# A change to a kernel

A Trainium2 kernel in raw Bass. Each change is traced through the code before it is run; then its result is given, and at the end why.

## The inputs

From the reference program:

~~~python
D_MODEL = 1024
BATCH = 1
SEQ = 256
DEPTH = 2
N_MIXERS = 4
RMS_EPS = 1e-6
D_FF = ((8 * D_MODEL // 3 + 255) // 256) * 256
DA_HEAD_DIM = 64
DA_HEADS = D_MODEL // (2 * DA_HEAD_DIM)
DA_QBLOCK = 128
RT_HEADS = 4
RT_KEY_DIM = D_MODEL // RT_HEADS
RT_VAL_DIM = 2 * RT_KEY_DIM
RT_CHUNK = 128
SG_WIDTH = 3 * D_MODEL
SG_GROUPS = 8
SG_CHUNK = 128
LRU_WIDTH = ((4 * D_MODEL // 3 + 255) // 256) * 256
LRU_BLOCK = 128
LRU_BLOCKS = LRU_WIDTH // LRU_BLOCK
CONV_WIDTH = 4
RG_C = 8.0
DEPTH_2 = 1
CHUNK = 64
N_PAST_CHUNKS = 8
BAND = (N_PAST_CHUNKS + 1) * CHUNK
ATT_HEADS = 8
ATT_HEAD_DIM = 64
ATT_WIDTH = ATT_HEADS * ATT_HEAD_DIM
MAX_REL = 256
N_REL = 2 * MAX_REL + 1
DN_HEADS = 4
DN_HEAD_DIM = 128
DN_WIDTH = DN_HEADS * DN_HEAD_DIM
CONV_K = 4
D_FF_2 = 4 * D_MODEL
EPS = 1e-6
SPLITS = [ATT_WIDTH, 2 * ATT_WIDTH, 3 * ATT_WIDTH,
          3 * ATT_WIDTH + 3 * DN_WIDTH,
          3 * ATT_WIDTH + 4 * DN_WIDTH,
          3 * ATT_WIDTH + 4 * DN_WIDTH + DN_HEADS]
def setup_inputs(seed=0):
    out = dict(first_inputs(seed))
    for name, value in second_inputs(seed + 1).items():
        if name != "x":
            out[name + "_2"] = value
    return out
def setup_inputs(seed=0):
    import zlib
    import numpy as np
    out = dict(_drawn_inputs(seed))
    spreads = {}
    factors = {'ffn1_norm': 2.981,
     'ffn2_norm': 4.856,
     'da_q_gain': 2.907,
     'da_k_gain': 2.851,
     'da_subln': 3.195,
     'rt_subln': 32.218,
     'att_q_gain_2': 3.797,
     'att_k_gain_2': 3.771,
     'att_out_gain_2': 21.867,
     'dn_out_gain_2': 32.512,
     'rel_bias_2': 7.787,
     'dn_a_log_2': 5.125,
     'ffn_norm_gain_2': 8.0}
    for name, (base, spread) in spreads.items():
        noise = np.random.default_rng([zlib.crc32(name.encode()), seed]).standard_normal(out[name].shape)
        drawn = base * np.exp(spread * noise) if base else spread * noise
        out[name] = __import__('jax').numpy.asarray(drawn.astype(out[name].dtype))
    for name, factor in factors.items():
        out[name] = (out[name] * factor).astype(out[name].dtype)
    return out
~~~

## The kernel

This version passes the check below. Parts that the changes do not touch are left out, as marked.

~~~python
from contextlib import ExitStack
import numpy as np
import concourse.bass as bass
from concourse import mybir
ALU = mybir.AluOpType
ACT = mybir.ActivationFunctionType
AX_X = mybir.AxisListType.X
F32 = mybir.dt.float32
F32R = mybir.dt.float32r
P = 128
T = 256
D = 1024
KD = D // P
EPS = 1e-6
RING = 3
# ... lines 16 to 18 left out
DA_H, DA_DH = 8, 64
LAM_INIT = 0.8 - 0.6 * float(np.exp(-0.3 * 0))
RT_H, RT_DK, RT_DV = 4, 256, 512
AT_H, AT_DH, N_REL, MAX_REL = 8, 64, 513, 256
CHUNK = 64
DN_H, DN_D, CONV_K = 4, 128, 4
FF2 = 4096
FF2C = FF2 // 512
LEVELS = 6
MASKED = -1e30
# ... lines 29 to 36 stand in the diff
    table = np.zeros((P, C_END), np.float32)
# ... lines 38 to 47 stand in the diff
    gamma = 1.0 - 2.0 ** (-5.0 - np.arange(RT_H, dtype=np.float64))
    decay = np.where(dist[:, None, :] >= 0, gamma[None, :, None] ** np.maximum(dist, 0)[:, None, :], 0.0)
    return {
        "c_table": table,
        "c_flip": np.ascontiguousarray(table[:, C_IDENT:C_IDENT + P][:, ::-1]),
# ... lines 53 to 55 left out
def first_then_second_block(nc, A, out):
    ctx = ExitStack()
    with ctx:
# ... lines 59 to 66 left out
        xg = sb("xg", [P, 2, D])
# ... lines 68 to 73 left out
        square = hid[:, :, :].rearrange("p t n -> p (t n)")
# ... lines 75 to 78 left out
        table = sb("table", [P, C_END])
        room = sb("room", [P, 2 * 6144])
# ... lines 81 to 105 left out
        da_proj, at = carve(0, 2, 3072)
        prob, at = carve(at, 2, 2, 384)
        prob1, at = carve(at, 384)
        mixed, at = carve(at, 2, 384)
        mixT, at = carve(at, 384)
        head_out, at = carve(at, 2, P)
        da_lam, at = carve(at, 4, DA_DH)
        lam_prod, at = carve(at, 2, DA_DH)
        subln, at = carve(at, P)
        rt_q, at = carve(0, 2, D)
        rt_k, at = carve(at, 2, D)
        rt_v, at = carve(at, 2, RT_H * RT_DV)
        rt_g, at = carve(at, 2, RT_H * RT_DV)
# ... lines 119 to 127 left out
        mx_dn, at = carve(0, 3, 2, 512)
        mx_gate, at = carve(at, 2, 512)
        mx_att, at = carve(at, 3, 2, 512)
        free = at
        conv_in, at = carve(at, 12, CONV_K - 1 + T)
        conv_v, at = carve(at, 4, T)
        conv_out = [qT[:, 4:8, :], kT[:, 4:8, :], conv_v]
        dn_qhT, dn_khT = qT[:, 4:8, :], kT[:, 4:8, :]
# ... lines 136 to 140 left out
        def by_pair(ap):
            return ap.rearrange("p (u n) -> p u n", u=8)
        def flat(ap):
# ... lines 144 to 162 stand in the diff
        dn_gain = gains[:, 0, 640:768]
        conv_w = sb("conv_w", [P, CONV_K * 12])
        a_log = sb("a_log", [P, DN_H])
# ... lines 166 to 171 left out
        (ab, zz, ez, uu, ln, dd, gg, beta, dec, etail, edec, bed, dn_ss, dn_rstd, att_ss, att_rs) = (
# ... lines 173 to 179 left out
        bank = [ctx.enter_context(nc.psum_tensor(f"bank{i}", [P, 512], F32)) for i in range(8)]
        ident = table[:, C_IDENT:C_IDENT + P]
# ... lines 182 to 201 left out
        dve_chain = sem("dve_chain")
# ... lines 203 to 252 left out
        mx_rows = sem("mx_rows")
        mx_diff = sem("mx_diff")
        mx_exprow = sem("mx_exprow")
        mx_masked = sem("mx_masked")
# ... lines 257 to 272 left out
        mx_gram = sem("mx_gram")
        mx_attT = sem("mx_attT")
        mx_N0 = sem("mx_N0")
        mx_N0T = sem("mx_N0T")
        mx_inv0 = sem("mx_inv0")
        mx_MT = sem("mx_MT")
        mx_Y = sem("mx_Y")
        mx_Ysb = sem("mx_Ysb")
        mx_Z = sem("mx_Z")
        mx_inv = sem("mx_inv")
        mx_val = sem("mx_val")
        mx_valsb = sem("mx_valsb")
# ... lines 285 to 319 left out
        FFN_BLOCKS = 3 * FFC
# ... lines 321 to 338 left out
            return tensor[:, 4 * (q // 2):4 * (q // 2) + 4, (q % 2) * P:(q % 2) * P + P]
        def by_four(ap):
# ... lines 341 to 352 stand in the diff
            return ap.unsqueeze(2).to_broadcast([P, ap.shape[1], P])
        def used(eng, n, turns=0):
# ... lines 355 to 357 left out
        def _(sp):
            def claim(n, turns):
                sp.wait_ge(lo_ready, n + 1 + RING * turns)
            def load_in_pair(n, w, j, c, turns=0):
                claim(n, turns)
                rows = w.rearrange("(j k p) n -> j p k n", k=4, p=P)[j]
                dst = raw[:, n % RING, :].rearrange("p (k h n) -> p k h n", k=4, h=2)
# ... lines 365 to 367 left out
            def load_in(n, w, j, col, turns=0):
                claim(n, turns)
                rows = w.rearrange("(j k p) n -> j p k n", k=4, p=P)[j]
                dst = raw[:, n % RING, :].rearrange("p (k n) -> p k n", k=4)
# ... lines 372 to 384 left out
            def load_first_half(kh):
                rows = ffn_weights[0][0].rearrange("(j k p) n -> j p k n", k=4, p=P)[0]
                dst = raw[:, 0, :].rearrange("p (k h n) -> p k h n", k=4, h=2)
# ... lines 388 to 432 left out
            def load_mix():
                w = A["w_in_2"][0].rearrange("(k p) n -> p k n", p=P)
                sp.dma_start(tail_w[:, :, :], w[:, :, 3584:3592]).then_inc(mx_small, 16)
                for dst, src in ((a_log, A["dn_a_log_2"][0]), (dt_bias, A["dn_dt_bias_2"][0])):
                    sp.dma_start(dst[:, :], src.partition_broadcast(P)).then_inc(mx_small, 16)
# ... lines 438 to 471 left out
        def _(act):
# ... lines 473 to 706 left out
            def mix():
# ... lines 708 to 720 left out
                def silu(s):
                    act.wait_ge(mx_conv, 12 * s + 12)
                    act.activation(flat(conv_out[s]), flat(conv_out[s]), ACT.Silu).then_inc(mx_silu, 1)
# ... lines 724 to 728 left out
                def squares(s):
# ... lines 730 to 732 left out
                    act.activation(flat(sq8), flat(dn_tok[s]), ACT.Square).then_inc(mx_dnsq, 1)
# ... lines 734 to 742 left out
                def turned_probabilities(h):
# ... lines 744 to 746 left out
                    act.activation(probT, bank[2][:, 0:384], ACT.Copy).then_inc(mx_PT, 1)
# ... lines 748 to 762 left out
                dst = [mx_dn[:, m, :, :] for m in range(3)] + [mx_att[:, m, :, :] for m in range(3)] + [mx_gate]
                def read(m):
                    read_chunk(n0, 18, m, dst[m], ACT.Silu if m == 6 else ACT.Copy, mx_pair[m])
                for m in range(3):
                    split(n0 + 2 * m + 2)
                    split(n0 + 2 * m + 3)
                    if m == 0:
                        act.wait_ge(mx_small, MX_SMALL)
                        act.activation(tail_hi[:, :, :], tail_w[:, :, :], ACT.Copy).then_inc(mx_tail_hi, 1)
                    read(m)
                act.wait_ge(mx_tail, 1)
                act.activation(tail_row, bank[6][0:8, 0:T], ACT.Copy).then_inc(mx_tail_sb, 1)
# ... lines 775 to 780 left out
                act.activation(conv_w[:, :], bank[7][:, 0:48], ACT.Copy).then_inc(mx_convw, 1)
# ... lines 782 to 804 left out
                act.wait_ge(mx_dec, 1)
                act.activation(edec, dec, ACT.Exp).then_inc(mx_etail, 1)
# ... lines 807 to 813 stand in the diff
                split(n0 + 13)
                tokens(0)
# ... lines 816 to 821 left out
                for c in range(2):
                    act.wait_ge(mx_aT_psum, 2 * c + 1)
                    act.activation(flat(qT[:, 2 * c:2 * c + 2, :]), bank[2 - 2 * c][:, :], ACT.Copy, scale=att_gain[:, 0:1])\
                        .then_inc(mx_aq, 1)
                for s in range(2):
                    for t in range(2):
                        act.wait_ge(mx_back_psum, 2 * s + t + 1)
                        act.activation((dn_qhT, dn_khT)[s][:, :, t * P:t * P + P], by_four(bank[4 + s * 2 + t][:, :]),
                                       ACT.Copy).then_inc(mx_back, 1)
                probabilities(0)
# ... lines 832 to 840 stand in the diff
                    probabilities(n + 1)
                act.wait_ge(mx_val, 1)
                for b in range(2):
                    act.activation(flat(quarter(dn_val, b)), bank[4 + b][:, :], ACT.Copy).then_inc(mx_valsb, 1)
# ... lines 845 to 854 left out
                act.activation(square[:, 0:512], bank[4][:, :], ACT.Square).then_inc(mx_osq, 1)
                turned_output(0, 0)
                act.wait_ge(mx_O, 4)
                act.activation(square[:, 512:1024], bank[5][:, :], ACT.Square).then_inc(mx_osq, 1)
# ... lines 859 to 864 left out
            act.dma_start(ident, A["c_table"][:, C_IDENT:C_IDENT + P]).then_inc(table_full, 16)
# ... lines 866 to 869 left out
            act.dma_start(table[:, P:], A["c_table"][:, P:]).then_inc(table_full, 16)
# ... lines 871 to 887 left out
        def _(pool):
            chain = [0]
            def link(ins):
                chain[0] += 1
                ins.then_inc(pool_chain, 1)
                pool.wait_ge(pool_chain, chain[0])
# ... lines 894 to 897 left out
            def split(n):
                pool.wait_ge(lo_ready, RING + n)
                pool.wait_ge(hi_ready, n + 1)
                pool.tensor_tensor(w_lo[:, n % RING, :], raw[:, n % RING, :], w_hi[:, n % RING, :].bitcast(F32),
                                   ALU.subtract).then_inc(lo_ready, 1)
            def da():
# ... lines 904 to 911 left out
                def q_squares(half):
                    pool.wait_ge(proj_read, 6 + 2 * (3 * half + 1))
                    if half:
                        pool.wait_ge(qk_sumsq, 4)
                    for t in range(2):
                        q = da_proj[:, t, half * 512:half * 512 + 512]
                        pool.tensor_tensor(xg[:, t, 0:512], q, q, ALU.mult).then_inc(qk_square, 1)
# ... lines 919 to 959 left out
            def mix():
# ... lines 961 to 965 left out
                pool.memset(bias[0:CHUNK, :, 0:CHUNK], MASKED).then_inc(mx_bias, 1)
                pool.wait_ge(mx_bias, 17)
                def att_squares(s):
# ... lines 969 to 976 left out
                    link(pool.tensor_scalar(att_ss[:, at], att_ss[:, at], 1.0 / AT_DH, EPS, ALU.mult, ALU.add))
# ... lines 978 to 980 left out
                for s in range(2):
                    pool.wait_ge(mx_dnss, s + 1)
                    link(pool.tensor_scalar(dn_ss[:, s, :], dn_ss[:, s, :], EPS, None, ALU.add))
                    ins = pool.tensor_tensor(dn_rstd[:, s, :], dn_ss[:, s, :], neghalf[:, 0:8], ALU.pow)
                    if s == 0:
                        link(ins)
                        ins = pool.tensor_scalar(dn_rstd[:, 0, :], dn_rstd[:, 0, :], DN_D ** -0.5, None, ALU.mult)
                    ins.then_inc(mx_dnr, 1)
                pool.wait_ge(mx_back_psum, 4)
# ... lines 990 to 1003 stand in the diff
                                           .then_inc(mx_gate_gain, 1)
                pool.wait_ge(mx_aoss, 2)
                link(pool.tensor_scalar(meansq[:, :], head_ss[:, :], 1.0 / 512, EPS, ALU.mult, ALU.add))
                pool.tensor_tensor(head_rstd[:, :], meansq[:, :], neghalf[:, 0:2], ALU.pow).then_inc(mx_aor, 1)
                pool.wait_ge(mx_oss, 2)
                link(pool.tensor_scalar(dn_ss[:, 0, :], dn_ss[:, 0, :], 1.0 / DN_D, EPS, ALU.mult, ALU.add))
                pool.tensor_tensor(dn_rstd[:, 0, :], dn_ss[:, 0, :], neghalf[:, 0:8], ALU.pow).then_inc(mx_or, 1)
            link(pool.memset(neghalf[:, :], -0.5))
# ... lines 1012 to 1020 left out
        def _(dve):
            chain = [0]
            def link(ins):
                chain[0] += 1
                ins.then_inc(dve_chain, 1)
                dve.wait_ge(dve_chain, chain[0])
            def mark(ins):
                chain[0] += 1
                ins.then_inc(dve_chain, 1)
                return chain[0]
            def split(n, turns=0):
                dve.wait_ge(hi_ready, n + 1 + RING * turns)
                dve.tensor_tensor(w_lo[:, n % RING, :], raw[:, n % RING, :], w_hi[:, n % RING, :].bitcast(F32),
                                  ALU.subtract).then_inc(lo_ready, 1)
# ... lines 1035 to 1069 left out
            def norm(g, scale=None, n=None):
                def lo(q):
                    dve.wait_ge(xt_hi_ready, 4 * g + q + 1)
                    dve.tensor_tensor(turned(xT_lo, q), by_four(bank[4 + q][:, :]), turned(xT_hi, q).bitcast(F32),
                                      ALU.subtract).then_inc(xt_lo_ready, 1)
# ... lines 1075 to 1172 left out
                def maxima(i):
                    for m in range(2):
                        dve.wait_ge(scores_ready, 2 * i + m + 1)
                        if i >= 2 and m == 0:
                            dve.wait_ge(da_exp, 4 * (i - 1))
                        for b in range(2):
                            cols = slice(0, P) if b == 0 else slice(P, 384)
                            dve.tensor_reduce(neg_max[:, i % 2, 2 * m + b:2 * m + b + 1], bank[6 + m][:, cols],
                                              AX_X, ALU.max, negate=True).then_inc(da_max, 1)
# ... lines 1182 to 1275 left out
            def mix():
# ... lines 1277 to 1279 left out
                def log_decay():
# ... lines 1281 to 1283 left out
                    dve.reciprocal(beta, beta).then_inc(mx_beta, 1)
# ... lines 1285 to 1298 left out
                def convolve(s):
                    dve.wait_ge(mx_conv_in, s + 1)
                    dve.wait_ge(mx_conv_in2, s + 1)
                    for j in range(1, CONV_K):
                        for k in range(4):
# ... lines 1304 to 1308 left out
                            dst = conv_out[s][:, k, :]
                            dve.scalar_tensor_tensor(dst, conv_in[:, c, j:j + T], conv_w[:, 12 * j + c:12 * j + c + 1],
                                                     dst, ALU.mult, ALU.add).then_inc(mx_conv, 1)
# ... lines 1312 to 1315 left out
                def att_normalise(s):
                    dve.wait_ge(qk_rnorm, 8 + s + 1)
                    for t in range(2):
                        u = 2 * s + t
                        qk = mx_att[:, s, t, :].rearrange("p (g d) -> p g d", d=AT_DH)
                        dve.tensor_tensor(qk, qk, att_rs[:, 8 * u:8 * u + 8].unsqueeze(2).to_broadcast([P, 8, AT_DH]),
                                          ALU.mult).then_inc(qk_normed, 1)
# ... lines 1323 to 1333 stand in the diff
                        cols = slice(0, P) if b == 0 else slice(P, 384)
                        dve.tensor_reduce(att_max[:, i, b:b + 1], bank[i % 2][:, cols], AX_X, ALU.max, negate=True)\
                            .then_inc(mx_max, 1)
                def att_out(g):
                    dve.wait_ge(mx_P, 8 * g + 8)
                    link(dve.reciprocal(att_recip[:, :, 4 * g:4 * g + 4], att_sum[:, :, 4 * g:4 * g + 4]))
                    dve.wait_ge(mx_AV, 4 * g + 4)
                    for t in range(2):
                        dve.tensor_tensor(att_y[:, t, g * 256:g * 256 + 256].rearrange("p (g d) -> p g d", d=AT_DH),
                                          bank[3][:, :].rearrange("p (h t d) -> p t h d", h=4, t=2)[:, t],
                                          att_recip[:, t, 4 * g:4 * g + 4].unsqueeze(2).to_broadcast([P, 4, AT_DH]),
                                          ALU.mult).then_inc(mx_ao, 1)
                def recur(n):
                    t, r = n // 2, slice(n % 2 * CHUNK, n % 2 * CHUNK + CHUNK)
                    val = flat(quarter(dn_val, t))[r, :]
                    if n == 0:
                        dve.wait_ge(mx_valsb, 4)
                        dve.tensor_copy(dn_vnew[r, :], val).then_inc(mx_vnew, 1)
                    else:
# ... lines 1353 to 1355 left out
                        dve.tensor_tensor(dn_vnew[r, :], val, bank[6][r, :], ALU.subtract).then_inc(mx_vnew, 1)
# ... lines 1357 to 1389 left out
                dve.tensor_copy(dec, bank[6][:, 16:24]).then_inc(mx_dec, 1)
# ... lines 1391 to 1393 left out
                split(n0 + 12)
                dve.wait_ge(mx_dec, 1)
# ... lines 1396 to 1404 stand in the diff
                link(dve.tensor_tensor(bed, beta, edec, ALU.mult))
                att_sum_squares(2)
                att_sum_squares(3)
                dve.wait_ge(table_full, 32)
                dve.wait_ge(mx_exprow, 3)
# ... lines 1410 to 1418 stand in the diff
                for t in range(2):
                    dve.wait_ge(mx_tok_psum, 4 + t + 1)
                    dve.tensor_tensor(quarter(dn_vbeta, t), by_four(bank[4 + t][:, :]), wide(beta[:, 4 * t:4 * t + 4]), ALU.mult)\
# ... lines 1422 to 1427 left out
                for c in range(2):
                    dve.wait_ge(mx_aT_psum, 2 * c + 2)
                    dve.tensor_scalar(flat(kT[:, 2 * c:2 * c + 2, :]), bank[3 - 2 * c][:, :], att_gain[:, 1:2], None,
# ... lines 1431 to 1482 stand in the diff
                recur(2)
                dve.wait_ge(mx_aor, 1)
# ... lines 1485 to 1489 left out
                def turned_output(p, b):
                    for t in range(2):
                        dve.wait_ge(yT_hi, 8 + 2 * p + t + 1)
                        at = (slice(None), slice(4 * p, 4 * p + 4), slice(t * P, t * P + P))
                        dve.tensor_tensor(xT_lo[at], by_four(bank[b + t][:, :]), xT_hi[at].bitcast(F32), ALU.subtract)\
# ... lines 1495 to 1527 left out
        def _(pe):
# ... lines 1529 to 1534 left out
            def turn(g, q):
                pe.wait_ge(xg_ready, 4 * g + q + 1)
                for k in range(4):
                    at = (q // 2) * 512 + k * P
                    tr = pe.transpose(bank[4 + q][:, k * P:k * P + P], xg[:, q % 2, at:at + P], ident)
                tr.then_inc(xt_psum, 1)
            def in_block(n, j, banks, turns=0, norm=None, done=None):
# ... lines 1542 to 1546 left out
                for t in range(2):
# ... lines 1548 to 1557 left out
                    if j == 1 and t == 0:
                        mm.then_inc(done, 1)
                mm.then_inc(wt_used, 1)
# ... lines 1561 to 1792 left out
            def rt():
                n0, n1 = first["rt_in"], first["rt_out"]
                project(n0, 6, 4, 6)
                for m in range(6, 12):
                    h = m - 8
                    pe.wait_ge(proj_read, 6 + 2 * (6 + (m - 1 if m >= 8 else 3 + m - 5)))
                    for j in range(2):
                        in_block(n0 + 2 * m + j, j, 2 * rt_pair[m], done=proj_done)
                        if h < 0:
                            c = 2 * (m - 6) + j
                            for s, src in enumerate((rt_q, rt_k)):
                                if c:
                                    pe.wait_ge((qT_ready, kT_ready)[s], 4 + c)
                                for k in range(2):
                                    for t in range(2):
                                        at = (2 * c + k) * P
                                        tr = pe.transpose(bank[6 + s][:, k * T + t * P:k * T + t * P + P],
                                                          src[:, t, at:at + P], ident)
                                tr.then_inc(qk_turned, 1)
                        elif j == 0:
# ... lines 1813 to 1817 left out
                            for cols, keys, queries in ((slice(0, T), slice(0, P), slice(0, T)),
                                                        (slice(T, 384), slice(P, T), slice(P, T))):
                                for k in range(2):
                                    mm = pe.matmul(bank[6][:, cols], kT[:, 2 * h + k, keys], qT[:, 2 * h + k, queries],
                                                   start=k == 0, stop=k == 1)
                            mm.then_inc(scores_ready, 1)
# ... lines 1824 to 1833 left out
                def turn_y(h):
# ... lines 1835 to 1837 left out
                    for t in range(2):
                        for k in range(4):
                            at = h * 512 + k * P
                            tr = pe.transpose(bank[6 + t][:, k * P:k * P + P], rt_g[:, t, at:at + P], ident)
                        tr.then_inc(yT_psum, 1)
# ... lines 1843 to 1852 left out
            def mix():
                n0, n1 = first["mix_in"], first["mix_out"]
                def tail():
                    pe.wait_ge(mx_tail_lo, 1)
                    for k in range(KD):
                        mm = split_product(bank[6][0:8, 0:T], tail_hi[:, k, :], tail_lo[:, k, :], xT_hi[:, k, :],
                                           xT_lo[:, k, :], k == 0, k == KD - 1)
                    mm.then_inc(mx_tail, 1)
                    pe.wait_ge(mx_small, MX_SMALL)
                    pe.transpose(bank[7][:, 0:48], conv_row, ident[0:48, 0:48]).then_inc(mx_convw_psum, 1)
                def turn_conv(c):
                    for k in range(2):
                        for t in range(2):
                            at = (c % 2 * 2 + k) * P
                            tr = pe.transpose(bank[2 + c % 4][:, k * T + t * P:k * T + t * P + P],
                                              mx_dn[:, c // 2, t, at:at + P], ident)
                    tr.then_inc(mx_conv_psum, 1)
                def rows(src, b):
                    for u in range(8):
# ... lines 1872 to 1877 stand in the diff
                        for h in range(4):
                            tr = pe.transpose(bank[4 + s % 2 * 2 + t][:, h * P:h * P + P],
                                              conv_out[s][:, h, t * P:t * P + P], ident)
                        tr.then_inc(mx_tok_psum, 1)
                def turn_att(c):
                    for s in range(2):
                        for k in range(2):
                            for t in range(2):
                                at = (2 * c + k) * P
                                tr = pe.transpose(bank[2 - 2 * c + s][:, k * T + t * P:k * T + t * P + P],
                                                  mx_att[:, s, t, at:at + P], ident)
                        tr.then_inc(mx_aT_psum, 1)
                def pair_scores(p):
                    if p:
                        pe.wait_ge(mx_P, 4 * p)
                    rows = [slice(m * AT_DH, (m + 1) * AT_DH) for m in range(2)]
# ... lines 1894 to 1901 left out
                def values(h):
# ... lines 1903 to 1905 left out
                    for b in range(3):
                        tr = pe.transpose(bank[2][:, b * P:b * P + P], prob_a[:, h % 2, b * P:b * P + P], ident)
                    tr.then_inc(mx_PT_psum, 1)
                def values_2(h):
                    pe.wait_ge(mx_PT, h + 1)
                    if h == 4:
                        pe.wait_ge(mx_ao, 2)
                    v = mx_att[:, 2, :, h * AT_DH:h * AT_DH + AT_DH]
                    o = [bank[3][:, h % 4 * P + t * AT_DH:h % 4 * P + (t + 1) * AT_DH] for t in range(2)]
                    pe.matmul(o[0], probT[:, 0:P], v[:, 0, :], start=True, stop=True)
                    pe.matmul(o[1], probT[:, P:T], v[:, 0, :], start=True, stop=False)
                    pe.matmul(o[1], probT[:, T:384], v[:, 1, :], start=False, stop=True).then_inc(mx_AV, 1)
                def recur(n):
                    t, r = n // 2, slice(n % 2 * CHUNK, n % 2 * CHUNK + CHUNK)
# ... lines 1920 to 1926 stand in the diff
                        pe.wait_ge(mx_valsb, 4)
                        pe.wait_ge(mx_qd, 1)
                    pe.wait_ge(mx_vnew, n + 1)
                    if n < 3:
                        for h in range(4):
                            mm = pe.matmul(bank[7][:, h * P:h * P + P], dn_ktail[r, 4 * t + h, :],
                                           dn_vnew[r, h * P:h * P + P], start=True, stop=True)
                        mm.then_inc(mx_SU, 1)
                    tok = slice(t * P + n % 2 * CHUNK, t * P + n % 2 * CHUNK + CHUNK)
                    if n:
                        for h in range(4):
                            at = slice(h * P, h * P + P)
                            pe.matmul(bank[4 + t][r, at], dn_qhT[:, h, tok], dn_state[(n - 1) % 2][:, at],
# ... lines 1940 to 1946 stand in the diff
                    for t in range(2):
                        for k in range(4):
                            tr = pe.transpose(bank[b + t][:, k * P:k * P + P], src[:, t, k * P:k * P + P], ident)
                        tr.then_inc(yT_psum, 1)
                for m in range(7):
                    for j in range(2):
# ... lines 1953 to 1956 left out
                        elif m == 3:
                            pe.wait_ge(proj_read, 6 + 2 * (18 + 3))
                            pe.wait_ge(mx_tail_sb, 1)
                            for t in range(2):
                                tr = pe.transpose(bank[6][:, t * 8:t * 8 + 8], tail_row[:, t * P:t * P + P], ident[0:8, 0:8])
                            tr.then_inc(mx_tail, 1)
# ... lines 1963 to 1969 left out
                        elif m == 4:
                            pe.wait_ge(mx_g, 1)
                            pe.wait_ge(table_full, 32)
                            pe.matmul(bank[6][:, 16:24], cum, gg, start=True, stop=True).then_inc(mx_cum, 1)
                        elif m == 5 and j == 0:
                            pe.wait_ge(mx_dec, 1)
                            pe.matmul(bank[6][:, 24:32], last_row, dec, start=True, stop=True).then_inc(mx_last, 1)
# ... lines 1977 to 1983 stand in the diff
                        elif m == 6 and j == 0:
                            pe.wait_ge(mx_last_diff, 1)
                            pe.wait_ge(mx_convw, 1)
                            to_tokens(1)
                        elif m == 6:
                            pe.wait_ge(mx_tok, 2)
# ... lines 1990 to 1996 stand in the diff
                pe.wait_ge(mx_tok, 4)
                pe.wait_ge(mx_vbeta, 2)
                for s in range(2):
                    pe.wait_ge(mx_dnn, s + 1)
                    for t in range(2):
                        for h in range(4):
                            tr = pe.transpose(bank[4 + s * 2 + t][:, h * P:h * P + P], dn_tok[s][:, 4 * t + h, :], ident)
                        tr.then_inc(mx_back_psum, 1)
                pe.wait_ge(mx_bias, 17)
                pe.wait_ge(mx_aq, 2)
# ... lines 2007 to 2057 stand in the diff
                recur(0)
                values_2(6)
                values(7)
                recur(1)
                values_2(7)
# ... lines 2063 to 2112 left out
~~~

## The check

Each version is built for the chip and then run in the instruction-level simulator with its race detector on. The run must end, and the outputs must be finite and agree with the reference within bounds. A version can fail by a data race, a semaphore race, a deadlock, NaN or inf, wrong values, a read of memory that it has not written, or a refusal by the build. The simulator fills memory that was never written with NaN and refuses most reads of bytes that still belong to an earlier tile.

## Change 1, to the kernel above

~~~diff
--- before.py
+++ after.py
@@ -29,8 +29,10 @@
 C_IDENT = 0
 C_CUM = C_IDENT + P
 C_LAST = C_CUM + P
-C_LEVEL = C_LAST + P
-C_END = C_LEVEL + LEVELS * P
+C_OWN_IDENT = C_LAST + P
+C_OWN_CUM = C_OWN_IDENT + CHUNK
+C_LEVEL = C_OWN_CUM + CHUNK
+C_END = C_LEVEL + LEVELS * CHUNK
 def constants():
     j = np.arange(P)[:, None]
     i = np.arange(P)[None, :]
@@ -38,10 +40,13 @@
     table[:, C_IDENT:C_IDENT + P] = i == j
     table[:, C_CUM:C_CUM + P] = (j <= i) & (j // CHUNK == i // CHUNK)
     table[:, C_LAST:C_LAST + P] = j == (i // CHUNK) * CHUNK + CHUNK - 1
+    jc, ic = j % CHUNK, i[:, :CHUNK]
+    table[:, C_OWN_IDENT:C_OWN_IDENT + CHUNK] = ic == jc
+    table[:, C_OWN_CUM:C_OWN_CUM + CHUNK] = jc <= ic
     for n in range(LEVELS):
         half = 1 << n
-        table[:, C_LEVEL + n * P:C_LEVEL + (n + 1) * P] = (
-            (j // (2 * half) == i // (2 * half)) & (j // half % 2 == 0) & (i // half % 2 == 1))
+        table[:, C_LEVEL + n * CHUNK:C_LEVEL + (n + 1) * CHUNK] = (
+            (jc // (2 * half) == ic // (2 * half)) & (jc // half % 2 == 0) & (ic // half % 2 == 1))
     dist = np.arange(T)[None, :] - j
     slopes = 2.0 ** (-8.0 * np.arange(1, DA_H + 1) / DA_H)
     alibi = np.where(dist[:, None, :] >= 0, -slopes[None, :, None] * dist[:, None, :], MASKED)
@@ -144,19 +149,20 @@
             return ap.rearrange("p a b -> p (a b)")
         dn_tok = [by_pair(room[:, s * 1024:s * 1024 + 1024]) for s in range(3)]
         dn_kbe, dn_ktail, dn_vbeta = dn_tok
-        dn_AT = by_pair(room[:, free:free + 1024])
-        dn_attT = by_pair(room[:, free + 1024:free + 2048])
-        dn_X = by_pair(room[:, free + 2048:free + 3072])
-        dn_XT = by_pair(flat(conv_v))
-        dn_LT = by_pair(xg[:, 0, :])
+        dn_AT = by_pair(room[:, free:free + 512])
+        dn_attT = by_pair(room[:, free + 1024:free + 1536])
+        dn_X = by_pair(room[:, free + 2048:free + 2560])
+        dn_XT = by_pair(flat(conv_v)[:, 0:512])
+        dn_LT = by_pair(xg[:, 0, 0:512])
         dn_exprow = by_pair(xg[:, 1, :])
-        dn_Y = by_pair(flat(dn_khT))
-        dn_val = dn_AT
-        dn_kcT = dn_X
+        dn_Y = by_pair(flat(dn_khT)[:, 0:512])
+        dn_val = by_pair(room[:, free:free + 1024])
+        dn_kcT = [by_pair(room[:, free + 2048 + c * 512:free + 2560 + c * 512]) for c in range(2)]
         dn_state, dn_vnew = [xg[:, 0, 0:512], flat(kT[:, 4:6, :])], xg[:, 0, 512:1024]
         dn_y = room[:, 0:1024].rearrange("p (t n) -> p t n", t=2)
         sq8 = by_pair(square)
-        dn_MT = sq8
+        dn_MT = [by_pair(square[:, 0:512]), by_pair(square[:, 512:1024])]
+        halves = [slice(0, CHUNK), slice(CHUNK, P)]
         att_y = mx_att[:, 0, :, :]
         out_gain = gains[:, 0, 0:512]
         conv_row = gains[0:CONV_K * 12, 0, 512:640]
@@ -341,12 +347,12 @@
             return ap.rearrange("p (k n) -> p k n", k=4)
         last_out = [first[a] + b - 1 for a, b in PHASES
                     if a not in ("da_in", "rt_in", "mix_in")]
-        level = [table[:, C_LEVEL + n * P:C_LEVEL + n * P + P].unsqueeze(1).to_broadcast([P, 8, P])
+        level = [table[:, C_LEVEL + n * CHUNK:C_LEVEL + n * CHUNK + CHUNK].unsqueeze(1).to_broadcast([P, 8, CHUNK])
                  for n in range(LEVELS)]
         cum = table[:, C_CUM:C_CUM + P]
         last_row = table[:, C_LAST:C_LAST + P]
-        sum_mask = cum.unsqueeze(1).to_broadcast([P, 8, P])
-        two_idents = ident.unsqueeze(1).to_broadcast([P, 4, P])
+        sum_mask = table[:, C_OWN_CUM:C_OWN_CUM + CHUNK].unsqueeze(1).to_broadcast([P, 8, CHUNK])
+        own_idents = table[:, C_OWN_IDENT:C_OWN_IDENT + CHUNK].unsqueeze(1).to_broadcast([P, 8, CHUNK])
         def quarter(ap, b):
             return ap[:, 4 * b:4 * b + 4, :]
         def wide(ap):
@@ -807,7 +813,7 @@
                 act.wait_ge(mx_last_diff, 1)
                 act.activation(etail, etail, ACT.Exp).then_inc(mx_etail, 1)
                 act.wait_ge(mx_rows, 1)
-                act.wait_ge(mx_diff, 8)
+                act.wait_ge(mx_diff, 1)
                 for b in range(2):
                     act.activation(flat(quarter(dn_exprow, b)), bank[4 + b][:, :], ACT.Exp).then_inc(mx_exprow, 1)
                 act.activation(flat(dn_LT), flat(dn_LT), ACT.Exp).then_inc(mx_exprow, 1)
@@ -832,9 +838,8 @@
                 turned_probabilities(0)
                 probabilities(1)
                 for n in range(1, LEVELS):
-                    for b in range(2):
-                        act.wait_ge(mx_Y, 2 * (n - 1) + b + 1)
-                        act.activation(flat(quarter(dn_Y, b)), bank[4 + b][:, :], ACT.Copy).then_inc(mx_Ysb, 1)
+                    act.wait_ge(mx_Y, n)
+                    act.activation(flat(dn_Y), bank[4][:, :], ACT.Copy).then_inc(mx_Ysb, 1)
                     if n <= 3:
                         split(n1 + n - 1)
                     turned_probabilities(n)
@@ -990,14 +995,14 @@
                 pool.tensor_tensor(dn_kbe, dn_tok[1], wide(bed), ALU.mult).then_inc(mx_ktail, 1)
                 pool.wait_ge(mx_ktail, 1)
                 pool.tensor_tensor(dn_ktail, dn_tok[1], wide(etail), ALU.mult).then_inc(mx_ktail, 1)
-                pool.wait_ge(mx_MT, 4)
+                pool.wait_ge(mx_MT, 2)
                 pool.tensor_tensor(dn_qhT[:, :, 0:P], dn_qhT[:, :, 0:P], quarter(dn_exprow, 0), ALU.mult)\
                     .then_inc(mx_ktail, 1)
-                pool.wait_ge(mx_MT, 6)
+                pool.wait_ge(mx_MT, 3)
                 pool.tensor_tensor(dn_qhT[:, :, P:T], dn_qhT[:, :, P:T], quarter(dn_exprow, 1), ALU.mult)\
                     .then_inc(mx_qd, 1)
                 pool.wait_ge(proj_read, 6 + 2 * 25)
-                pool.wait_ge(mx_MT, 8)
+                pool.wait_ge(mx_MT, 4)
                 for t in range(2):
                     pool.tensor_tensor(by_four(mx_gate[:, t, :]), by_four(mx_gate[:, t, :]),
                                        dn_gain[:, :].unsqueeze(1).to_broadcast([P, 4, P]), ALU.mult)\
@@ -1323,11 +1328,10 @@
                 def sum_squares(s):
                     dve.wait_ge(mx_dnsq, s + 1)
                     dve.tensor_reduce(dn_ss[:, s, :], sq8, AX_X, ALU.add).then_inc(mx_dnss, 1)
-                def level_mask(n, b):
-                    if n > 1:
-                        dve.wait_ge(mx_Y, 2 * (n - 2) + b + 1)
-                    dve.tensor_tensor(quarter(dn_MT, b), quarter(dn_AT, b), level[n][:, 4 * b:4 * b + 4, :], ALU.mult)\
-                        .then_inc(mx_MT, 1)
+                def level_mask(n):
+                    if n > 2:
+                        dve.wait_ge(mx_Y, n - 2)
+                    dve.tensor_tensor(dn_MT[n % 2], dn_AT, level[n], ALU.mult).then_inc(mx_MT, 1)
                 def maxima(i):
                     dve.wait_ge(mx_S, i + 1)
                     for b in range(2):
@@ -1396,9 +1400,13 @@
                 dve.wait_ge(mx_last, 1)
                 dve.tensor_tensor(etail, bank[6][:, 24:32], dec, ALU.subtract).then_inc(mx_last_diff, 1)
                 dve.wait_ge(mx_rows, 1)
-                for u in range(8):
-                    dve.tensor_scalar(dn_LT[:, u, :], bank[4 + u // 4][:, u % 4 * P:u % 4 * P + P], dec[:, u:u + 1], 0.0,
-                                      ALU.subtract, ALU.min).then_inc(mx_diff, 1)
+                for b in range(2):
+                    for r in halves:
+                        last = dve.tensor_tensor(quarter(dn_LT, b)[r], by_four(bank[4 + b][:, :])[r, :, r],
+                                                 dec[r, 4 * b:4 * b + 4].unsqueeze(2).to_broadcast([CHUNK, 4, CHUNK]),
+                                                 ALU.subtract)
+                link(last)
+                dve.tensor_scalar(flat(dn_LT), flat(dn_LT), 0.0, None, ALU.min).then_inc(mx_diff, 1)
                 convolve(2)
                 split(n0 + 13)
                 dve.wait_ge(mx_etail, 2)
@@ -1410,9 +1418,7 @@
                 link(dve.tensor_tensor(dn_LT, dn_LT, sum_mask, ALU.mult))
                 dve.wait_ge(mx_rows, 2)
                 dve.wait_ge(mx_conv, 36)
-                for b in range(2):
-                    dve.tensor_tensor(flat(quarter(dn_AT, b)), flat(quarter(dn_LT, b)), bank[2 + b][:, :], ALU.mult)\
-                        .then_inc(mx_masked, 1)
+                dve.tensor_tensor(flat(dn_AT), flat(dn_LT), bank[2][:, :], ALU.mult).then_inc(mx_masked, 1)
                 sum_squares(0)
                 att_normalise(0)
                 att_normalise(1)
@@ -1431,52 +1437,36 @@
                                       ALU.mult).then_inc(mx_ak, 1)
                 maxima(0)
                 maxima(1)
-                dve.wait_ge(mx_masked, 2)
-                gram = []
-                for b in range(2):
-                    dve.wait_ge(mx_gram, b + 1)
-                    gram.append(mark(dve.tensor_tensor(flat(quarter(dn_AT, b)), flat(quarter(dn_AT, b)), bank[4 + b][:, :],
-                                                       ALU.mult)))
-                for b in range(2):
-                    dve.wait_ge(dve_chain, gram[b])
-                    dve.tensor_tensor(quarter(dn_X, b), quarter(dn_AT, b), level[0][:, 4 * b:4 * b + 4, :], ALU.mult)\
-                        .then_inc(mx_N0, 1)
-                first_XT = []
-                for b in range(2):
-                    dve.wait_ge(mx_N0, b + 1)
-                    first_XT.append(mark(dve.tensor_tensor(quarter(dn_XT, b), two_idents, quarter(dn_X, b), ALU.subtract)))
-                for b in range(2):
-                    dve.wait_ge(mx_N0T, b + 1)
-                    dve.wait_ge(dve_chain, first_XT[b])
-                    dve.tensor_tensor(quarter(dn_X, b), two_idents, by_four(bank[4 + b][:, :]), ALU.subtract)\
-                        .then_inc(mx_inv0, 1)
-                    level_mask(1, b)
-                for b in range(2):
-                    dve.wait_ge(mx_gram, 3 + b)
-                    dve.tensor_tensor(flat(quarter(dn_attT, b)), flat(quarter(dn_LT, b)), bank[6 + b][:, :], ALU.mult)\
-                        .then_inc(mx_attT, 1)
+                dve.wait_ge(mx_masked, 1)
+                dve.wait_ge(mx_gram, 1)
+                link(dve.tensor_tensor(flat(dn_AT), flat(dn_AT), bank[4][:, :], ALU.mult))
+                dve.tensor_tensor(dn_X, dn_AT, level[0], ALU.mult).then_inc(mx_N0, 1)
+                dve.wait_ge(mx_N0, 1)
+                link(dve.tensor_tensor(dn_XT, own_idents, dn_X, ALU.subtract))
+                dve.wait_ge(mx_N0T, 1)
+                dve.tensor_tensor(dn_X, own_idents, by_pair(bank[5][:, :]), ALU.subtract).then_inc(mx_inv0, 1)
+                level_mask(1)
+                dve.wait_ge(mx_gram, 2)
+                dve.tensor_tensor(flat(dn_attT), flat(dn_LT), bank[7][:, :], ALU.mult).then_inc(mx_attT, 1)
                 for n in range(1, LEVELS):
                     if n + 1 < LEVELS:
-                        for b in range(2):
-                            level_mask(n + 1, b)
+                        level_mask(n + 1)
                     if n == 4:
                         att_out(0)
                     elif n > 1:
                         split(n1 + min(n - 2, 2))
-                    for b in range(2):
-                        dve.wait_ge(mx_Z, 2 * (n - 1) + b + 1)
-                        if n > 1:
-                            dve.wait_ge(mx_inv, 4 * (n - 2) + 2 * b + 2)
-                        for dst, src in ((dn_X, bank[4 + b]), (dn_XT, bank[6 + b]))[n // (LEVELS - 1):]:
-                            dve.tensor_tensor(flat(quarter(dst, b)), flat(quarter(dst, b)), src[:, :], ALU.subtract)\
-                                .then_inc(mx_inv, 1)
-                        if b == 0:
-                            maxima(n + 1)
+                    for z, (dst, src) in enumerate(((dn_X, bank[5]), (dn_XT, bank[6]))):
+                        if z or n + 1 < LEVELS:
+                            dve.wait_ge(mx_Z, min(2 * n - 1 + z, 2 * LEVELS - 3))
+                            if n > 1:
+                                dve.wait_ge(mx_inv, 2 * n - 3 + z)
+                            dve.tensor_tensor(flat(dst), flat(dst), src[:, :], ALU.subtract).then_inc(mx_inv, 1)
+                    maxima(n + 1)
                 maxima(7)
                 dve.wait_ge(mx_val, 1)
-                dve.wait_ge(mx_inv, 4 * (LEVELS - 2) + 2)
+                dve.wait_ge(mx_inv, 2 * LEVELS - 3)
                 for b in range(2):
-                    dve.tensor_copy(flat(quarter(dn_kcT, b)), bank[6 + b][:, :]).then_inc(mx_valsb, 1)
+                    dve.tensor_copy(flat(dn_kcT[b]), bank[6 + b][:, :]).then_inc(mx_valsb, 1)
                 recur(0)
                 recur(1)
                 att_out(1)
@@ -1872,6 +1862,18 @@
                         mm = pe.matmul(bank[b + u // 4][:, u % 4 * P:u % 4 * P + P],
                                        src[:, u:u + 1].to_broadcast([P, P]), ident, start=True, stop=True)
                     mm.then_inc(mx_rows, 1)
+                def own_rows(src, b):
+                    for u in range(8):
+                        for r in halves:
+                            mm = pe.matmul(bank[b][r, u * CHUNK:u * CHUNK + CHUNK], src[:, u:u + 1].to_broadcast([P, CHUNK]),
+                                           ident[:, r], start=True, stop=True)
+                    mm.then_inc(mx_rows, 1)
+                def by_chunk(dst, lhsT, rhs):
+                    for u in range(8):
+                        for r in halves:
+                            mm = pe.matmul(dst[r, u * CHUNK:u * CHUNK + CHUNK], lhsT[r, u, :], rhs[r, u, :],
+                                           start=True, stop=True)
+                    return mm
                 def to_tokens(s):
                     pe.wait_ge(mx_silu, s + 1)
                     for t in range(2):
@@ -1920,7 +1922,7 @@
                     if n:
                         pe.wait_ge(mx_state, 4 * (n - 1) + 1)
                         for h in range(4):
-                            mm = pe.matmul(bank[6][r, h * P:h * P + P], dn_kcT[:, 4 * t + h, r],
+                            mm = pe.matmul(bank[6][r, h * P:h * P + P], dn_kcT[n % 2][:, 4 * t + h, :],
                                            dn_state[(n - 1) % 2][:, h * P:h * P + P], start=True, stop=True)
                         mm.then_inc(mx_KS, 1)
                     else:
@@ -1940,7 +1942,7 @@
                                       start=h == 0, stop=False)
                     for h in range(4):
                         at = slice(h * P, h * P + P)
-                        mm = pe.matmul(bank[4 + t][r, at], dn_attT[r, 4 * t + h, r], dn_vnew[r, at],
+                        mm = pe.matmul(bank[4 + t][r, at], dn_attT[r, 4 * t + h, :], dn_vnew[r, at],
                                        start=n == 0, stop=n == 0 or h == 3)
                     mm.then_inc(mx_O, 1)
                 def turn_output(p, src, b):
@@ -1977,7 +1979,7 @@
                             pe.wait_ge(mx_conv_in, 3)
                             pe.wait_ge(mx_conv_in2, 3)
                             rows(dec, 4)
-                            rows(beta, 2)
+                            own_rows(beta, 2)
                         elif m == 5:
                             pe.wait_ge(mx_exprow, 2)
                             to_tokens(0)
@@ -1990,7 +1992,7 @@
                             to_tokens(2)
                         in_block(n0 + 2 * m + j, j, mx_pair[m] * 2, norm=6 if m == 0 else None, done=proj_done)
                 pe.wait_ge(qk_normed, 12)
-                pe.wait_ge(mx_masked, 2)
+                pe.wait_ge(mx_masked, 1)
                 turn_att(0)
                 pe.wait_ge(proj_read, 6 + 2 * 25)
                 turn_att(1)
@@ -2007,51 +2009,48 @@
                 pe.wait_ge(mx_ak, 2)
                 pair_scores(0)
                 pe.wait_ge(mx_back, 4)
-                for b, rhs in ((4, dn_khT), (6, dn_qhT)):
+                for b, rhs in ((4, dn_khT), (7, dn_qhT)):
                     for u in range(8):
-                        tok = slice(u // 4 * P, u // 4 * P + P)
-                        mm = pe.matmul(bank[b + u // 4][:, u % 4 * P:u % 4 * P + P], dn_khT[:, u % 4, tok],
-                                       rhs[:, u % 4, tok], start=True, stop=True)
-                        if u % 4 == 3:
-                            mm.then_inc(mx_gram, 1)
-                for b in range(2):
-                    pe.wait_ge(mx_N0, b + 1)
-                    for u in range(4):
-                        tr = pe.transpose(bank[4 + b][:, u * P:u * P + P], dn_X[:, 4 * b + u, :], ident)
-                    tr.then_inc(mx_N0T, 1)
+                        for r in halves:
+                            tok = slice(u // 4 * P + r.start, u // 4 * P + r.stop)
+                            mm = pe.matmul(bank[b][r, u * CHUNK:u * CHUNK + CHUNK], dn_khT[:, u % 4, tok],
+                                           rhs[:, u % 4, tok], start=True, stop=True)
+                    mm.then_inc(mx_gram, 1)
+                pe.wait_ge(mx_N0, 1)
+                for u in range(8):
+                    for r in halves:
+                        mm = pe.matmul(bank[5][r, u * CHUNK:u * CHUNK + CHUNK], dn_X[r, u, :], ident[r, r],
+                                       start=True, stop=True)
+                mm.then_inc(mx_N0T, 1)
                 values(0)
                 for n in range(1, LEVELS):
-                    for b in range(2):
-                        pe.wait_ge(mx_MT, 2 * (n - 1) + b + 1)
-                        if n == 1:
-                            pe.wait_ge(mx_inv0, b + 1)
-                        else:
-                            pe.wait_ge(mx_inv, 4 * (n - 2) + 2 * b + 2)
-                        for u in range(4 * b, 4 * b + 4):
-                            mm = pe.matmul(bank[4 + b][:, u % 4 * P:u % 4 * P + P], dn_MT[:, u, :], dn_X[:, u, :],
-                                           start=True, stop=True)
-                        mm.then_inc(mx_Y, 1)
-                        if b == 0:
-                            values_2(n - 1)
+                    pe.wait_ge(mx_MT, n)
+                    if n == 1:
+                        pe.wait_ge(mx_inv0, 1)
+                    else:
+                        pe.wait_ge(mx_inv, 2 * n - 3)
+                    by_chunk(bank[4], dn_MT[n % 2], dn_X).then_inc(mx_Y, 1)
+                    values_2(n - 1)
                     if n % 2:
                         pair_scores((n + 1) // 2)
-                    for b in range(2):
-                        pe.wait_ge(mx_Ysb, 2 * (n - 1) + b + 1)
-                        if n == 1:
-                            pe.wait_ge(mx_attT, b + 1)
-                        for u in range(4 * b, 4 * b + 4):
-                            at = slice(u % 4 * P, u % 4 * P + P)
-                            if n < LEVELS - 1:
-                                pe.matmul(bank[4 + b][:, at], dn_XT[:, u, :], dn_Y[:, u, :], start=True, stop=True)
-                            mm = pe.matmul(bank[6 + b][:, at], dn_Y[:, u, :], dn_XT[:, u, :], start=True, stop=True)
-                        mm.then_inc(mx_Z, 1)
+                    pe.wait_ge(mx_Ysb, n)
+                    if n > 1:
+                        pe.wait_ge(mx_inv, 2 * n - 2)
+                    if n + 1 < LEVELS:
+                        by_chunk(bank[5], dn_XT, dn_Y).then_inc(mx_Z, 1)
+                    by_chunk(bank[6], dn_Y, dn_XT).then_inc(mx_Z, 1)
                     values(n)
-                pe.wait_ge(mx_inv, 4 * (LEVELS - 2) + 2)
+                pe.wait_ge(mx_inv, 2 * LEVELS - 3)
                 pe.wait_ge(mx_ktail, 2)
+                pe.wait_ge(mx_attT, 1)
                 for u in range(8):
-                    at = slice(u % 4 * P, u % 4 * P + P)
-                    pe.matmul(bank[4 + u // 4][:, at], dn_XT[:, u, :], dn_vbeta[:, u, :], start=True, stop=True)
-                    mm = pe.matmul(bank[6 + u // 4][:, at], dn_kbe[:, u, :], dn_XT[:, u, :], start=True, stop=True)
+                    for r in halves:
+                        pe.matmul(bank[4 + u // 4][r, u % 4 * P:u % 4 * P + P], dn_XT[r, u, :], dn_vbeta[r, u, :],
+                                  start=True, stop=True)
+                for u in range(8):
+                    for c, r in enumerate(halves):
+                        mm = pe.matmul(bank[6 + c][:, u * CHUNK:u * CHUNK + CHUNK], dn_kbe[r, u, :], dn_XT[r, u, :],
+                                       start=True, stop=True)
                 mm.then_inc(mx_val, 1)
                 values_2(5)
                 values(6)
~~~

### Trace

1. Hunks in order.
 - Constants: adds `C_OWN_IDENT` and `C_OWN_CUM`; the level masks become 64 wide. `C_END` goes from 1152 to 896.
 - Views: AT, attT, X, XT, LT, Y and each `dn_MT` are now `[P, 8, 64]`. `dn_kcT` is two such tiles, `dn_val` keeps 1024 columns, and `halves` is new.
 - Masks: `level`, `sum_mask`, `own_idents`.
 - ACT: `mx_diff` 8→1; one Y copy per level from bank 4.
 - Pool: `mx_MT` waits 4/6/8→2/3/4.
 - DVE: `level_mask(n)`, LT by halves, `mx_masked` 1, the inverse loop, `dn_kcT` copies.
 - PE: `own_rows` (bank 2), `by_chunk`, grams in banks 4 and 7, N0T in 5, Y in 4, Z in 5 and 6, val in 4 to 7.

2. Constants. `jc` is [128,1] and `ic` is [1,64], so each mask is [128,64]. Partition p stands for token p mod 64 of its own chunk, and every old mask was block diagonal over chunks, so nothing is lost. `table[:, P:]` still loads everything after ident in one DMA, and DVE waits `table_full` 32 before its first mask.

3. LT. `rows(dec, 4)` puts dec[n,u] into columns of banks 4 and 5. `by_four(bank[4 + b])[r, :, r]` is [64,4,64]; the output `quarter(dn_LT, b)[r]` and the broadcast dec have the same shape. There is one PSUM input and one SBUF input, both starting at partition 0 or 64, which is legal.
 Does `link(last)` cover the first three writes before `dve.tensor_scalar(flat(dn_LT), ...)`? The Trainium skill's TensorE page states that ACT and DVE queues are strict FIFO, and the increment fires on the last one's completion. The wait therefore follows all four.
 `mx_diff` then reaches 1, and ACT waits 1 before reading banks 4 and 5 and before exponentiating LT in place. That also keeps the two readers of those banks apart.

4. Beta. `own_rows` writes bank 2 at [r, 64u:64u+64] with K=128, M=64: out[m,n] = beta[r.start+n,u]. Sixteen matmuls fill all 128 partitions by 512 columns. `start=True` clears bits only, and nothing accumulates. DVE reads bank 2 after `mx_rows` 2, then `mx_masked` becomes 1. The PE wait before `turn_att` and the DVE wait are both lowered to 1. Bank 3 is simply no longer used here.

5. Overlaps in room and xg. AT, attT and X start at free, free+1024 and free+2048, inside conv_in's 3108 columns. The first write of AT follows `mx_conv` 36. XT lies in conv_v, which `to_tokens(2)` reads; DVE writes XT after `mx_gram` 1, later on PE.
 Y lies in khT columns 0:512. ACT writes it after `mx_Y` 1, which follows both grams in PE order. `dn_val` covers AT, whose last reader is `level_mask(5)`; PE waits `mx_MT` 5 long before `mx_val`.
 kcT covers X plus free+2560 to free+3072; PE's last X read is Y of n=5, before `mx_val`. vnew at xg columns 512:1024 no longer overlaps LT, and state[0] still does; LT's last reader is DVE's attT product, and DVE waits `mx_SU` 1 before that write, which PE sends after its `mx_attT` 1 wait.

6. Grams and first inverse. PE waits `mx_back` 4, so ACT has emptied banks 4 to 7. Bank 4 receives K·K and bank 7 receives K·Q, one `mx_gram` each. DVE: wait 1, AT product with link, X, `mx_N0`, wait, XT with link. N0T as `matmul(bank[5][r], dn_X[r,u,:], ident[r,r])` gives X[n,m], a per-chunk transpose. `dn_X` is overwritten after `mx_N0T` 1, when PE has read it. attT takes bank 7 after `mx_gram` 2.
 Could bank 7 be rewritten too early? PE next writes it in the val phase, after `pe.wait_ge(mx_attT, 1)`.

7. Row tiles sharing a bank. In `by_chunk`, r=0:64 uses row tile 0 and output quadrants 0 and 1; r=64:128 uses row tile 64 and quadrants 2 and 3. The PSUM page carries a broad warning about different row tiles in one bank, while its measured collision is per bank and quadrant. These pairs never share a quadrant. The kc products do cover all 128 partitions from both row tiles, but `bank[6 + c]` separates them by bank. Val in banks 4 and 5 again splits by quadrant.

8. Counts in the inverse loop. Z: two increments for n=1..4, one for n=5, total 9. inv: also 9.
 - n=1: PE waits MT 1 and inv0 1, then Y into bank 4; bank 4's gram reader finished before `mx_N0`. ACT copies at Y 1, and PE waits Ysb 1. Z goes to 5 (its N0T reader precedes inv0) and 6. DVE waits Z 1, then 2.
 - n=3: PE waits inv 3 (X of n=2 done, bank 5 free) for Y, then inv 4 (XT done, bank 6 free) for Z. DVE waits Z 5 and inv 3, then Z 6 and inv 4: each matches its own previous write.
 - n=5: PE waits inv 7, then 8; Z writes only bank 6. DVE skips z=0 and waits min(10,9)=9 and inv 8. The final waits, 2·6−3=9, are met.
 X updates after Z 2n−1 cannot disturb Z, which reads only XT and Y.

9. MT double buffer. n=1 uses half 1, n=2 half 0. `level_mask(3)` waits Y 1, 4 waits Y 2, 5 waits Y 3: each is the previous PE reader of that half. Earlier sq8 reads are DVE's own `sum_squares`. On Pool, `mx_MT` 2 comes after DVE waited `mx_gram` 2, so qhT is scaled after the gram read it; 3 and 4 are reached.

10. Circular waits? `maxima(n+1)` now follows both Z updates. For n=1 it needs scores of `pair_scores(1)`, issued before Z 1. `pair_scores(2)` at n=3 needs P 8, from `probabilities(3)` at ACT's n=2, after DVE's n=2 maxima. `att_out(0)` at n=4 needs AV 4, from `values_2(3)` after Y 4, which needs only MT 4 and inv 5, both earlier on DVE. DVE splits at n=2,3,5 follow ACT splits at n=1,2,3. No cycle appears.

11. Val and recur. val = XT[r].T @ vbeta[r]; kcT[c] = kbe[r].T @ XT[r], [128,64] per u. `mx_valsb` is 2+2=4. recur reads `dn_kcT[n % 2][:, 4 * t + h, :]`, M=64, and `dn_attT[r, 4 * t + h, :]`, both matching the chunk. Before the val phase, banks 4, 5, 6 and 7 are freed by Ysb 5, inv 7, inv 9 and attT 1.

12. Weighing. No fault follows from the printed lines. The riskiest new access is the bank 7 reuse by kc after attT, closed by `pe.wait_ge(mx_attT, 1)`. What is left open is a hidden waiter on a shrunken semaphore. The forecast is a pass.

Verdict before the run: it passes the check (chance of passing: 85 in 100).

### Result

The version passed the check. It also gave the right result on a Trainium2 chip.

## Why change 1 passed

A near version failed with a data race:

~~~text
PsumBankConflict: PSUM bank conflict (core 0): PE WRITE(bank6) and the earlier PE WRITE(bank6) both use PSUM bank 6, partitions 0-31, and nothing orders them: the earlier instruction is PE instruction #5693 and engine PE is only synchronized with PE instructions through #5687. PSUM collision: two Tensor Engine matmuls from different row tiles (stationary operands at SBUF partitions 0 and 64, tiling mode 64x128) write the same PSUM bank quadrant (partitions 0-127 and 0-127) without ordering. The PE array runs different row tiles of one tiling mode concurrently; on trn2 this is NRT error 1004 (PSUM_COLLISION) at 4 or more fp32 columns per matmul and silently wrong sums at 1-2 columns.
[cut]
~~~

From that version to this one:

~~~diff
--- before.py
+++ after.py
@@ -158,5 +158,5 @@
         dn_Y = by_pair(flat(dn_khT)[:, 0:512])
         dn_val = by_pair(room[:, free:free + 1024])
-        dn_kcT = by_pair(room[:, free + 2048:free + 3072])
+        dn_kcT = [by_pair(room[:, free + 2048 + c * 512:free + 2560 + c * 512]) for c in range(2)]
         dn_state, dn_vnew = [xg[:, 0, 0:512], flat(kT[:, 4:6, :])], xg[:, 0, 512:1024]
         dn_y = room[:, 0:1024].rearrange("p (t n) -> p t n", t=2)
@@ -1467,5 +1467,5 @@
                 dve.wait_ge(mx_inv, 2 * LEVELS - 3)
                 for b in range(2):
-                    dve.tensor_copy(flat(quarter(dn_kcT, b)), bank[6 + b][:, :]).then_inc(mx_valsb, 1)
+                    dve.tensor_copy(flat(dn_kcT[b]), bank[6 + b][:, :]).then_inc(mx_valsb, 1)
                 recur(0)
                 recur(1)
@@ -1923,5 +1923,5 @@
                         pe.wait_ge(mx_state, 4 * (n - 1) + 1)
                         for h in range(4):
-                            mm = pe.matmul(bank[6][r, h * P:h * P + P], dn_kcT[:, 4 * t + h, r],
+                            mm = pe.matmul(bank[6][r, h * P:h * P + P], dn_kcT[n % 2][:, 4 * t + h, :],
                                            dn_state[(n - 1) % 2][:, h * P:h * P + P], start=True, stop=True)
                         mm.then_inc(mx_KS, 1)
@@ -2045,10 +2045,11 @@
                 pe.wait_ge(mx_attT, 1)
                 for u in range(8):
-                    at = slice(u % 4 * P, u % 4 * P + P)
                     for r in halves:
-                        pe.matmul(bank[4 + u // 4][r, at], dn_XT[r, u, :], dn_vbeta[r, u, :], start=True, stop=True)
-                    for r in halves:
-                        mm = pe.matmul(bank[6 + u // 4][:, u % 4 * P + r.start:u % 4 * P + r.stop], dn_kbe[r, u, :],
-                                       dn_XT[r, u, :], start=True, stop=True)
+                        pe.matmul(bank[4 + u // 4][r, u % 4 * P:u % 4 * P + P], dn_XT[r, u, :], dn_vbeta[r, u, :],
+                                  start=True, stop=True)
+                for u in range(8):
+                    for c, r in enumerate(halves):
+                        mm = pe.matmul(bank[6 + c][:, u * CHUNK:u * CHUNK + CHUNK], dn_kbe[r, u, :], dn_XT[r, u, :],
+                                       start=True, stop=True)
                 mm.then_inc(mx_val, 1)
                 values_2(5)
~~~

The product most easily broken is the `dn_kbe` one. Its contraction is now 64 partitions, so `dn_kbe[r, u, :]` starts at SBUF partition 0 or 64: two row tiles. Its output still spans all 128 partitions. Two such matmuls in one bank share every quadrant. The line that keeps them apart is `bank[6 + c][:, u * CHUNK:u * CHUNK + CHUNK]`: row tile 0 writes only bank 6, row tile 64 only bank 7.

The near version wrote `bank[6 + u // 4][:, u % 4 * P + r.start:u % 4 * P + r.stop]` for both halves. The message matches: bank 6, stationary operands at partitions 0 and 64, mode 64x128, partitions 0-127 for both. The message numbers only the earlier of the two writes, but these are the only bank 6 matmuls with a 64-partition contraction that the repair changes, so the pair is two `dn_kbe` products of different halves. `dn_kcT` and its copies and reads in `recur` follow the new layout.

The other products that this change splits into two row tiles (`by_chunk`, the N0T and `dn_vbeta` matmuls) write `[r, ...]`, which are different quadrants. The kernel before the change contracted all 128 partitions here, so it had one row tile.

The rule comes from the message and the PSUM page: unordered writes from different row tiles of one tiling mode into one bank and quadrant collide. The chip run also gave the right result.

The trace in hindsight. Step 7 decided it: it paired the `kc` products with `bank[6 + c]`, exactly what the near version lacked. The recounts hold: `C_END` 896, nine `mx_Z` and nine `mx_inv` increments, final wait 2·6−3 = 9, `mx_valsb` 4.

Step 12 named bank 7's reuse after `mx_attT` as the riskiest access; the near run points to step 7's bank split. Step 10 omits that `values_2(3)` also waits `mx_PT` 4; ACT's `turned_probabilities(3)` at n=3 precedes it. Steps 9 and 10 lean partly on left-out bodies such as `probabilities`. The pass settles step 12's doubt about a hidden waiter for this build.

To carry over. When a matmul's contraction is cut from 128 to 64 partitions at starts 0 and 64, check that outputs of the two row tiles, if of one tiling mode, land in different banks or different quadrants, or are ordered by a wait or an explicit drain; disjoint columns of one bank do not suffice.
